# A change to a kernel

A Trainium2 kernel in Tile. Each change is traced through the code before it is run; then its result is given, and at the end why.

## The inputs

From the reference program:

~~~python
D_MODEL = 1024
BATCH = 1
SEQ = 1024
DEPTH = 1
CTX_LEN = 256
GRID_W = 64
D_CONV = 1024
CONV_W = 3
N_HEADS = 8
DK = 64
DV = 128
D_MLSTM = N_HEADS * DV
D_FF = 4 * D_MODEL
CHUNK = 128
N_DIR = 2
N_BRANCH = 2
EPS = 1e-6
STATE_SPLITS = (N_HEADS * DK, D_MLSTM, N_DIR * N_HEADS, N_DIR * N_HEADS)
REST_SPLITS = (N_HEADS * DK, D_MLSTM, D_CONV, D_CONV, D_CONV, N_BRANCH * D_MODEL)
COL_SPLITS = STATE_SPLITS + REST_SPLITS
D_IN = sum(COL_SPLITS)
N_STATE_COLS = sum(STATE_SPLITS)
COL_OFFSETS = tuple(np.cumsum(COL_SPLITS)[:-1].tolist())
STATE_OFFSETS = tuple(np.cumsum(STATE_SPLITS)[:-1].tolist())
F_GATE_OFFSET = N_HEADS * DK + D_MLSTM + N_DIR * N_HEADS
kernel_name = "hybrid_conv_mlstm_prefix_dit"
_drawn_inputs = setup_inputs
def setup_inputs(seed: int = 0) -> dict:
    key = jax.random.key(seed)
    ks = jax.random.split(key, 20)
    def nrm(k, shape, s):
        return jax.random.normal(k, shape, jnp.float32) * s
    b_in = nrm(ks[7], (DEPTH, D_IN), 0.02)
    b_in = b_in.at[:, F_GATE_OFFSET:F_GATE_OFFSET + N_DIR * N_HEADS].add(
        jnp.tile(jnp.linspace(3.0, 6.0, N_HEADS), N_DIR))
    return {
        "x": nrm(ks[0], (BATCH, SEQ, D_MODEL), 1.0),
        "c": nrm(ks[1], (BATCH, D_MODEL), 1.0),
        "ctx": nrm(ks[2], (BATCH, CTX_LEN, D_MODEL), 1.0),
        "c_ctx": nrm(ks[3], (D_MODEL,), 1.0),
        "w_mod": nrm(ks[4], (DEPTH, D_MODEL, 6 * D_MODEL), 0.5 * D_MODEL ** -0.5),
        "b_mod": nrm(ks[5], (DEPTH, 6 * D_MODEL), 0.02),
        "norm1_w": 1.0 + nrm(ks[6], (DEPTH, D_MODEL), 0.02),
        "w_in": nrm(ks[8], (DEPTH, D_MODEL, D_IN), D_MODEL ** -0.5),
        "b_in": b_in,
        "conv_w": nrm(ks[9], (DEPTH, CONV_W, D_CONV), 0.5),
        "mlstm_norm_w": 1.0 + nrm(ks[10], (DEPTH, D_MLSTM), 0.02),
        "w_conv_out": nrm(ks[11], (DEPTH, D_CONV, D_MODEL), D_CONV ** -0.5),
        "w_mlstm_out": nrm(ks[12], (DEPTH, D_MLSTM, D_MODEL), D_MLSTM ** -0.5),
        "w_out": nrm(ks[13], (DEPTH, D_MODEL, D_MODEL), D_MODEL ** -0.5),
        "norm2_w": 1.0 + nrm(ks[14], (DEPTH, D_MODEL), 0.02),
        "w_ff1": nrm(ks[15], (DEPTH, D_MODEL, D_FF), D_MODEL ** -0.5),
        "w_ff2": nrm(ks[16], (DEPTH, D_FF, D_MODEL), D_FF ** -0.5),
        "final_norm_w": 1.0 + nrm(ks[17], (D_MODEL,), 0.02),
    }
def setup_inputs(seed=0):
    import zlib
    import numpy as np
    out = dict(_drawn_inputs(seed))
    spreads = {}
    factors = {'ctx': 24.792,
     'c_ctx': 27.344,
     'norm1_w': 6.798,
     'mlstm_norm_w': 64.0,
     'norm2_w': 48.784,
     'final_norm_w': 8.045,
     'w_mlstm_out': 3.082}
    for name, (base, spread) in spreads.items():
        noise = np.random.default_rng([zlib.crc32(name.encode()), seed]).standard_normal(out[name].shape)
        drawn = base * np.exp(spread * noise) if base else spread * noise
        out[name] = __import__('jax').numpy.asarray(drawn.astype(out[name].dtype))
    for name, factor in factors.items():
        out[name] = (out[name] * factor).astype(out[name].dtype)
    return out
~~~

## The kernel

This version passes the check below. Parts that the changes do not touch are left out, as marked.

~~~python
from contextlib import ExitStack
import concourse.bass as bass
import concourse.tile as tile
from concourse import mybir
from concourse._compat import with_exitstack
F32 = mybir.dt.float32
F32R = mybir.dt.float32r
AF = mybir.ActivationFunctionType
ALU = mybir.AluOpType
PSUM = bass.MemoryType.PSUM
P = 128
D = 1024
KT = 8
T = 1024
TT = 8
NCTX = 2
H = 8
NF = 32
EPS = 1e-6
NPG = 37
NPG2 = 4
PUMP = 1300.0
F32N = (1, 2, 3, 4, 5, 8)
LO_G = (1, 4, 5, 6, 9, 11, 12, 15)
ORDER = (
# ... lines 26 to 32 left out
MOD_RATE = 0.16
YC = 448
U_K, U_Q, U_O, U_X, U_GC, U_GB, U_MA, U_MB = 0, 4, 8, 16, 24, 32, 40, 48
NUNIT = 56
COLS = {}
# ... lines 38 to 41 left out
NCOL = _off
CST = {}
# ... lines 44 to 49 left out
NCST = _off
@with_exitstack
def tile_block(ctx: ExitStack, tc: tile.TileContext, x, cx, w_mod1, w_mod, w_v0, w_v, w_unit, w_conv, w_mls, w_o, w_f1, w_f2, cols_d, rows_d, cst_d, out):
# ... lines 53 to 55 left out
        def __init__(self, e):
            self.e = e
        def __getattr__(self, name):
            f = getattr(self.e, name)
            def call(*a, **kw):
                i = f(*a, **kw)
                if pinned[0]:
                    tc.keep_in_program_order(i)
                return i
            return call
    V, A, G, PE, SY = Engine(nc.vector), Engine(nc.scalar), Engine(nc.gpsimd), Engine(nc.tensor), nc.sync
    cpool = ctx.enter_context(tc.tile_pool(name="cpool", bufs=1))
    dpool = ctx.enter_context(tc.tile_pool(name="dpool", bufs=1, space=bass.MemoryType.DRAM))
    pg = ctx.enter_context(tc.tile_pool(name="pg", bufs=NPG))
    ws = ctx.enter_context(tc.tile_pool(name="ws", bufs=2))
    def store(dst, src):
        nc.gpsimd.dma_start(dst, src)
    def dma(dst, src, pin=True):
        i = SY.dma_start(dst, src)
        if pin:
            tc.keep_in_program_order(i)
    uid = [0]
    def nm(s):
        uid[0] += 1
        return f"{s}_{uid[0]}"
    def page(shape, dt=F32, name="pg"):
        return pg.tile(shape, dt, tag="pg", name=nm(name))
    def half(name):
        return ws.tile([P, 512], F32, tag="half", name=nm(name), bufs=4)
    cols = cpool.tile([P, NCOL], F32, name="cols")
    cst0 = cpool.tile([P, NCST0], F32, name="cst0")
    cst1 = page([P, NCST - NCST0], name="cst1")
    def col(name, i=0, n=1):
        o = COLS[name][0] + i
        return cols[:, o : o + n]
    def C(name):
        o, n = CST[name]
        if o < NCST0:
            return cst0[:, o : o + n]
        return cst1[:, o - NCST0 : o - NCST0 + n]
    ident, flip = C("ident"), C("flip")
    mask = C("mask").rearrange("p (d t) -> p d t", d=2)
    def split(src, hi, lo, eng_hi=None, eng_lo=None, pin=False):
        p, pinned[0] = pinned[0], pinned[0] or pin
        V.tensor_copy(hi, src) if eng_hi is V else A.activation(hi, src, AF.Copy)
        (eng_lo or G).tensor_tensor(lo, src, hi.bitcast(F32), op=ALU.subtract)
        pinned[0] = p
    def load_w_now(src, eng_lo=None, eng_hi=None):
        n = 1024
        st = ws.tile([P, n], F32, tag="wst", name=nm("wst"))
        dma(st, src, pin=False)
        hi = ws.tile([P, n], F32R, tag="whi", name=nm("whi"))
        lo = ws.tile([P, n], F32R, tag="wlo", name=nm("wlo"))
        split(st, hi, lo, eng_hi, eng_lo)
        return hi, lo
    stream, ready = [], []
    def fetch(n=1):
        while stream and len(ready) < n:
            ready.append(load_w_now(*stream.pop(0)))
    def take():
        fetch(1)
        w = ready.pop(0)
        fetch(1)
        return w
    pumps = []
    credit = [0.0]
    def pump_one():
        while pumps:
            try:
                next(pumps[0])
                return
            except StopIteration:
                pumps.pop(0)
    def pump(ns):
        credit[0] += ns
        while credit[0] >= PUMP:
            credit[0] -= PUMP
            pump_one()
    def keep(f):
        def call(*a, **kw):
            p, pinned[0] = pinned[0], True
            f(*a, **kw)
            pinned[0] = p
        return call
    def drain():
        while pumps:
            pump_one()
    dma(cols, cols_d)
    ps_es = ExitStack()
    wm = ps_es.enter_context(tc.tile_pool(name="wm", bufs=2))
    psg = ctx.enter_context(tc.tile_pool(name="psg", bufs=3, space=PSUM))
    psm = ps_es.enter_context(tc.tile_pool(name="psm", bufs=1, space=PSUM))
    psg2, turn = [], [0]
    def bank(tag="g"):
        if tag == "g":
            pool = psg
            if psg2:
                pool = (psg, psg2[0])[turn[0] % 8 > 2]
                turn[0] += 1
            return pool.tile([P, 512], F32, tag="g", name=nm("psg"))
        return psm.tile([P, 512], F32, tag=tag, name=nm("ps" + tag), bufs=2 if tag == "o" else 1)
    sig = cpool.tile([P, 16], F32, name="sig")
    A.activation(sig, col("c2", 0, 16), AF.Sigmoid)
    sil = cpool.tile([P, 8, 2], F32, name="sil")
    V.tensor_tensor(sil, col("c2", 0, 16).rearrange("p (v k) -> p k v", v=2), sig.rearrange("p (v k) -> p k v", v=2), op=ALU.mult)
    silr = cpool.tile([P, 8, 4], F32R, name="silr")
    V.tensor_copy(silr[:, :, 0:2], sil)
    V.tensor_tensor(silr[:, :, 2:4], sil, silr[:, :, 0:2].bitcast(F32), op=ALU.subtract)
    sil4 = cpool.tile([P, 8, 4], F32, name="sil4")
    V.memset(sil4, 0.0)
    V.tensor_copy(sil4[:, :, 0:2], sil)
    eps_c = cpool.tile([P, 1], F32, name="eps_c")
# ... lines 168 to 170 left out
    def wide(st, eng_hi=None, eng_lo=None):
        hi, lo = page([P, 1024], F32R, "whi"), page([P, 1024], F32R, "wlo")
        split(st, hi, lo, eng_hi, eng_lo, pin=True)
        return hi, lo
    def load_wide(src, **kw):
        st = page([P, 1024], name="wst")
        dma(st, src)
        return wide(st, **kw)
    def load_wide_s(src, **kw):
        st = ws.tile([P, 1024], F32, tag="wst", name=nm("wst"))
        dma(st, src)
        return wide(st, **kw)
    dma(cst0, cst_d[:, :NCST0])
    def rstd_of(xt, scratch):
        ss = ws.tile([P, 1], F32, tag="ss", name=nm("ss"))
        keep(A.activation)(scratch, xt, AF.Square, accum_out=ss)
        sd = ws.tile([P, 1], F32, tag="sd", name=nm("sd"))
        A.activation(sd, ss, AF.Sqrt, bias=eps_c, scale=1.0 / D)
        rs = ws.tile([P, 1], F32, tag="rs", name=nm("rs"))
        V.reciprocal(rs, sd)
        return rs
    def transposed(tiles, k):
        b = bank(("m0", "o", "m1", "o")[k % 4])
        for j, t in enumerate(tiles):
            PE.transpose(b[:, j * P : (j + 1) * P], xs[t][:, k * P : (k + 1) * P], ident)
        return b[:, : len(tiles) * P]
    comb = ws.tile([4, 2], F32, tag="comb", name="comb", bufs=1)
# ... lines 198 to 200 left out
    mod1 = cpool.tile([P, 2, 2, 8], F32, name="mod1")
    bmod1 = col("bmod", 0, 16).rearrange("p (s k) -> p s k", s=2)
    def mod_load(n):
        w = page([P, 1024], name="wmod")
        dma(w, w_mod1[n // 2, n % 2])
        if n in F32N:
            return [(sil4, w)]
        hi, lo = [page([P, 1024], F32R, t_) if n % 2 else ws.tile([P, 1024], F32R, tag=t_, name=nm(t_)) for t_ in ("whi", "wlo")]
        A.activation(hi, w, AF.Copy)
        lows["o", n] = lambda: (G if n in LO_G else V).tensor_tensor(lo, w, hi.bitcast(F32), op=ALU.subtract)
        return [(silr, hi), (silr, lo)]
    def mod_rows(k):
        b = bank("o")[0:4, 0:256]
        for n in (2 * k, 2 * k + 1):
            ops = loads.pop(n)
            for j in range(4):
                for i, (a, w_) in enumerate(ops):
                    PE.matmul(b, a[:, 4 * (n % 2) + j, :], w_[:, j * 256 : j * 256 + 256], start=n % 2 == 0 and j == 0 and i == 0, stop=n % 2 == 1 and j == 3 and i == len(ops) - 1)
        return b
    def mod_cols(k, r):
        for s_ in range(2):
            PE.matmul(mcol[:, 4 * k + 2 * s_ : 4 * k + 2 * s_ + 2], r[:, s_ * P : (s_ + 1) * P], comb, start=True, stop=True)
        V.tensor_tensor(mod1[:, :, :, k], mcol[:, 4 * k : 4 * k + 4].rearrange("p (s v) -> p v s", s=2), bmod1[:, :, k][:, None, :].to_broadcast([P, 2, 2]), op=ALU.add)
        V.tensor_scalar(mod1[:, :, 1, k], mod1[:, :, 1, k], 1.0, col("n1", k), op0=ALU.add, op1=ALU.mult)
    hh_ = [page([P, T], F32R, "hh") for _ in range(KT)]
    hl_ = [page([P, T], F32R, "hl") for _ in range(KT)]
    def modulate(src, hi, sh, sc, i, keep=None):
        tmp = keep if keep is not None else half("mtmp")[:, : src.free_size()]
        if i % 2 and keep is None:
            A.activation(tmp, src, AF.Identity, bias=sh, scale=sc)
        else:
            V.tensor_scalar(tmp, src, sc, sh, op0=ALU.mult, op1=ALU.add)
        if hi is not None:
            A.activation(hi, tmp, AF.Copy)
        return tmp
    def modulate_split(src, hi, lo, sh, sc, i, keep=None):
        tmp = modulate(src, hi, sh, sc, i, keep)
        if hi is not None:
            (G if i % 2 else V).tensor_tensor(lo, tmp, hi.bitcast(F32), op=ALU.subtract)
    def cs_(k):
        return slice((k % 4) * 256, (k % 4) * 256 + 256)
    PASS = ((0, 0), (0, 1), (1, 0))
    def gemm_unit(w, act, rate=1.0):
        o = [bank(), bank()]
        for hf in range(2):
            for k in range(KT):
                for i, (a, b) in enumerate(PASS):
                    PE.matmul(o[hf], w[a][:, k * P : (k + 1) * P], act[b][k][:, hf * 512 : hf * 512 + 512], start=k == 0 and i == 0, stop=k == KT - 1 and i == 2)
                pump(650 * rate)
        return o
    hT = (hh_, hl_)
    def gemm_k(w, act, hf, o, k):
        for i, (a, b) in enumerate(PASS):
            for w_, o_ in zip(w, o):
                PE.matmul(o_, w_[a][:, k * P : (k + 1) * P], act[b][k][:, hf * 512 : hf * 512 + 512], start=k == 0 and i == 0, stop=k == KT - 1 and i == 2)
    def gemm_half(w, act, hf, o):
        for k in range(KT):
            gemm_k(w, act, hf, o, k)
    kb8 = cpool.tile([P, 4], F32, name="kb8")
    V.tensor_scalar(kb8, col("unit_b", U_K, 4), 0.125, None, op0=ALU.mult)
    def evac_k(p, kT, o, hf):
        A.activation(kT[:, hf * 512 : hf * 512 + 512], o, AF.Identity, bias=kb8[:, p : p + 1], scale=0.125)
    def evac_q(p, q2, o, hf):
        for hh in range(2):
            for dd in range(2):
                A.activation(
                    q2[hf][dd * 64 : dd * 64 + 64, hh, :], o[hh * 64 : hh * 64 + 64, :],
                    AF.Identity, bias=col("unit_b", U_Q + p)[hh * 64 : hh * 64 + 64, :],
                )
# ... lines 270 to 280 left out
    gb = wm.tile([P, 32], F32, name="gb", bufs=1)
    dma(gb, rows_d[0:1, 1024:1056].to_broadcast([P, 32]))
    gz = wm.tile([P, 2, 160], F32, tag="e", name="gz", bufs=3)
    def v_out(p):
        vb = wm.tile([P, 256], F32, tag="vb", name=nm("vb"), bufs=1)
        dma(vb, rows_d[0:1, p * 256 : p * 256 + 256].to_broadcast([P, 256]), pin=p == 0)
        va = [page([P, 2, 4, 129], name="va") for _ in range(2)]
        vc = wm.tile([P, 2, 2, 129], F32, tag="vc", name=nm("vc"), bufs=1)
        for t_ in (*va, vc):
            G.memset(t_[:, :, :, 128:129], 1.0)
        return va, vc, vb
    def load_v0(i):
        kn = min(3, KT - 3 * i)
        st = ws.tile([P, 1024], F32, tag="wst", name=nm("v0s"))[:, :864].rearrange("p (k n) -> p k n", n=288)
        dma(st[:, :kn, :], w_v0[:, 3 * i : 3 * i + kn, :])
        hi, lo = [ws.tile([P, 3, 288], F32R, tag=t_, name=nm(t_)) if i < 2 else page([P, 3, 288], F32R, t_) for t_ in ("whi", "wlo")]
        A.activation(hi[:, :kn, :], st[:, :kn, :], AF.Copy)
        lows["b", i] = lambda: V.tensor_tensor(lo[:, :kn, :], st[:, :kn, :], hi[:, :kn, :].bitcast(F32), op=ALU.subtract)
        return [(hi[:, k, :], lo[:, k, :]) for k in range(kn)]
    def begin_v(p):
        wts = []
        fetch(2)
        for _ in range(2):
            hi, lo = [w.rearrange("p (k n) -> p k n", n=256) for w in ready.pop(0)]
            wts += [(hi[:, k, :], lo[:, k, :]) for k in range(4)]
            fetch(1)
        return *v_out(p), wts, 256
    def chunk_v(p, c, vs):
        _, _, _, wts, n = vs
        o = bank()
        for k in range(KT):
# ... lines 312 to 316 left out
            for i, (a, b) in enumerate(((0, 0), (0, 1), (1, 0))):
                PE.matmul(o[:, :n], acts[a], wts[k][b], start=k == 0 and i == 0, stop=k == KT - 1 and i == 2)
            if k % 4 == 3:
                pump(1300)
        return o
    def chunk_out(p, c, vs, o):
        va, vc, vb, _, _ = vs
        dst = va[c // 4][:, :, c % 4, 0:128] if c < 8 else vc[:, :, c - 8, 0:128]
        V.tensor_tensor(dst, o[:, 0:256].rearrange("p (h v) -> p h v", h=2), vb.rearrange("p (h v) -> p h v", h=2), op=ALU.add)
        if p == 0:
            for i in range(2):
                gd_ = (gz[:, i, 0:128].rearrange("p (d c h) -> p d c h", d=2, c=8)[:, :, c] if c < 8 else gz[:, i, 128:160].rearrange("p (d c h) -> p d c h", d=2, c=2)[:, :, c - 8])
                s_ = slice(i * 16, i * 16 + 16)
                V.tensor_tensor(gd_, o[:, 256 + i * 16 : 272 + i * 16].rearrange("p (d h) -> p d h", d=2), gb[:, s_].rearrange("p (d h) -> p d h", d=2), op=ALU.add)
    def proj_v(p):
        vs = begin_v(p)
        for c in (8, 9, 0, 1, 2, 3, 4, 5, 6, 7):
            chunk_out(p, c, vs, chunk_v(p, c, vs))
            if c == 5:
                fetch(1)
        return vs[:2]
    def proj_k(p):
# ... lines 339 to 346 left out
        for k in range(KT):
            for i, (a, b) in enumerate(PASS):
                PE.matmul(o[:, :256], w[a][:, k * P : (k + 1) * P], (hch, hcl)[b][k // 4][:, cs_(k)], start=k == 0 and i == 0, stop=k == KT - 1 and i == 2)
        pump(2600)
        A.activation(kcT, o[:, :256], AF.Identity, bias=kb8[:, p : p + 1], scale=0.125)
        return kT, kcT
    def proj_q(p):
        q2 = [page([P, 2, 512], name="q2") for _ in range(2)]
        o = gemm_unit(take(), hT)
        for hf in range(2):
            evac_q(p, q2, o[hf], hf)
        return q2
    gt = {n_: cpool.tile([P, 160 if n_ == "a" else 128], F32, name="gt_" + n_) for n_ in ("a", "wk", "gd")}
    ga = gt["a"]
    gv = {n_: t_[:, 0:128].rearrange("p (d c h) -> p d c h", d=2, c=8) for n_, t_ in gt.items()}
    wkc = cpool.tile([P, 2, 2, 8], F32, name="wkc")
    md = cpool.tile([P, 8, 8], F32, name="md")
    hsT = [None] * H
    nmd = dpool.tile([2, P, P], F32, name="nmd")
    nmv = nmd.rearrange("i (d c h) t -> i d c h t", d=2, c=8)
    def gates():
        IF = cst1[:, 0:256]
# ... lines 369 to 372 left out
        def small(n):
            i = next(i for i in range(3) if used[i] + n <= 1024)
            used[i] += n
            return sm[i][:, used[i] - n : used[i]]
# ... lines 377 to 417 left out
        at = small(128)
# ... lines 419 to 474 left out
    wqz = [wm.tile([P, 2, 2, 128], F32, name=f"wqz{i}", bufs=1) for i in range(2)]
    for t_ in wqz:
        G.memset(t_, 0.0)
    def mlstm(p, va, vc, kT, kcT, q2):
        h0 = 2 * p
        cs = [page([P, 2, 4, 129], name="cs") for _ in range(2)]
        def C_(t, c):
            return t[c // 4][:, :, c % 4, :]
        def weighted_k(src, wk):
            kt_ = bank("u")
            PE.transpose(kt_[:, 0:128], src, ident)
            kw = wm.tile([P, 2, 2, 64], F32, tag="kw", name=nm("kw"))
            V.tensor_tensor(
                kw, kt_[:, 0:128].rearrange("p (h k) -> p h k", h=2)[:, :, None, :].to_broadcast([P, 2, 2, 64]),
                wk.rearrange("p d h -> p h d")[:, :, :, None].to_broadcast([P, 2, 2, 64]), op=ALU.mult)
            return kw.rearrange("p h d k -> p h (d k)")
# ... lines 491 to 509 left out
        def prep(c):
            e = wm.tile([P, 2, 2, 128], F32, tag="e", name=nm("e"), bufs=3)
            dma(e, nmv[0, :, c, h0 : h0 + 2, :].unsqueeze(0).to_broadcast([P, 2, 2, 128]), pin=False)
            w = wm.tile([P, 2, 128], F32, tag="w", name=nm("w"))
# ... lines 514 to 524 left out
        def scores(c, e):
            sd = []
            for hh in range(2):
                lo_ = slice(hh * 64, hh * 64 + 64)
                mt = bank(("m0", "m1")[hh])
                PE.matmul(mt[:, 0:128], kT[lo_, c * P : (c + 1) * P], q2[c // 4][lo_, hh, (c % 4) * P : (c % 4) * P + P], start=True, stop=True)
                sdt = wm.tile([P, 2, 128], F32, tag="sdt", name=nm("sdt"), bufs=3)
                keep(V.tensor_tensor)(sdt, mt[:, None, 0:128].to_broadcast([P, 2, 128]), e[:, :, hh], op=ALU.mult)
                sd.append(sdt)
            return sd
# ... lines 535 to 545 left out
        ssq = wm.tile([P, 2, 8], F32, tag="ssq", name=nm("ssq"), bufs=2)
        for c in range(8):
# ... lines 548 to 561 left out
            for hh in range(2):
                o2 = ots[hh][:, 0:258].rearrange("p (d v) -> p d v", d=2)
                dn = wm.tile([P, 2], F32, tag="dn", name=nm("dn"))
                V.tensor_tensor(dn, o2[:, :, 128], gv["gd"][:, :, c, h0 + hh], op=ALU.max)
                V.scalar_tensor_tensor(dn, o2[:, :, 128], -1.0, dn, op0=ALU.mult, op1=ALU.max)
                rcp = wm.tile([P, 2], F32, tag="rcp", name=nm("rcp"))
# ... lines 568 to 571 left out
                sq = wm.tile([P, 128], F32, tag="sq", name=nm("sq"), bufs=1)
# ... lines 573 to 594 left out
    TILES = (range(4), range(4, 8), range(8, 10))
    def feat(g, k):
        v, sl = (0, slice(g * 512, g * 512 + 512)) if g < 2 else (1, cs_(k))
        hi, lo = (hh_[k], hl_[k]) if g < 2 else (hch[k // 4], hcl[k // 4])
        return hi[:, sl], lo[:, sl], mod1[:, v, 0, k : k + 1], mod1[:, v, 1, k : k + 1]
    def load(t):
        xs[t] = page([P, D], name="x")
        dma(xs[t], x[t * P : (t + 1) * P, :] if t < 8 else cx[(t - 8) * P : (t - 7) * P, :])
    def square(t):
        xh = page([P, D], name="xh")
        ss = ws.tile([P, 1], F32, tag="ss", name=nm("ss"))
        A.activation(xh, xs[t], AF.Square, accum_out=ss)
        sd = ws.tile([P, 1], F32, tag="sd", name=nm("sd"))
        A.activation(sd, ss, AF.Sqrt, bias=eps_c, scale=1.0 / D)
        made["h", t] = xh, sd
    def hat(t):
        xh, sd = made.pop(("h", t))
        rs = ws.tile([P, 1], F32, tag="rs", name=nm("rs"))
        V.reciprocal(rs, sd)
        V.tensor_scalar(xh, xs[t], rs, None, op0=ALU.mult)
        xs[t] = xh
    def item(i):
# ... lines 617 to 647 left out
        elif op == "w":
            st = ws.tile([P, 1024], F32, tag="wst", name=nm("wst"))
# ... lines 650 to 681 left out
    def evac2(o, f):
        for hf in range(2):
            f(o[hf], slice(hf * 512, hf * 512 + 512))
# ... lines 685 to 690 left out
        def f(b, s):
            sg = half("sg")
            A.activation(sg, b, AF.Sigmoid, bias=col("unit_b", U_O + h))
            V.tensor_tensor(sg, sg, hsT[h][:, s], op=ALU.mult)
            split(sg, hi[:, s], lo[:, s], eng_lo=V)
# ... lines 696 to 701 left out
    B = (Bh, Bl)
    ps_es.close()
    psg2.append(ctx.enter_context(tc.tile_pool(name="psg2", bufs=5, space=PSUM)))
    pg2 = ctx.enter_context(tc.tile_pool(name="pg2", bufs=NPG2))
    def page2(shape, dt=F32, name="pg2"):
        return pg2.tile(shape, dt, tag="pg2", name=nm(name))
    def gated(mu, act, n, f, rate=0.0):
        om = gemm_unit(take(), hT, rate)
        sg = [half("sg") for _ in range(2)]
        for hf in range(2):
            A.activation(sg[hf], om[hf], AF.Sigmoid, bias=col("unit_b", mu + n))
        oy = gemm_unit(take(), act, rate)
        for hf in range(2):
            f(oy[hf], sg[hf], slice(hf * 512, hf * 512 + 512))
    m2 = cpool.tile([P, 4, 8], F32, name="m2")
    ones_r = pg2.tile([P, P], F32R, tag="ones", name="ones_r", bufs=1)
    V.tensor_copy(ones_r, C("ones"))
    def mod_rest():
        for s in range(4):
            acc = page([P, D], name="macc")
            for k in range(KT):
                st = pg2.tile([P, D], F32, tag="mst", name=nm("mst"), bufs=1)
# ... lines 724 to 743 left out
    def grow(s, bs=None):
        g = page([P, D], name="grow")
        for hf in range(2):
            b = bs[hf] if bs else bank()
            for k in range(4):
                PE.transpose(b[:, k * P : (k + 1) * P], m2[:, s, 4 * hf + k : 4 * hf + k + 1].to_broadcast([P, P]), ident)
            A.copy(g[:, hf * 512 : hf * 512 + 512], b)
        return g
# ... lines 752 to 758 left out
    def split_a():
        hi, lo = page([P, T], F32R, "Ah"), page([P, T], F32R, "Al")
        split(Af.pop(0), hi, lo)
        Ah.append(hi)
        Al.append(lo)
# ... lines 764 to 784 left out
        def f(b, sg, s):
            V.tensor_tensor(sg, b, sg, op=ALU.mult)
            G.tensor_tensor(t2[n][:, s], t2[n][:, s], sg, op=ALU.add)
        gated(U_MA, (Ah, Al), n, f)
    Mp = {}
    for hf in range(2):
        for n in range(KT):
            if n % 2 == 0:
                Mp[hf, n // 2] = page([P, 2, 512], F32R, "Mh"), page([P, 2, 512], F32R, "Ml")
            hi, lo = Mp[hf, n // 2]
            split(t2[n][:, hf * 512 : hf * 512 + 512], hi[:, n % 2], lo[:, n % 2], eng_lo=V if n % 2 else G)
    g1 = grow(0)
    x1 = [None] * TT
    x1s = dpool.tile([TT, P, D], F32, name="x1s")
    f0 = [page([P, 2, 512], name="f0") for _ in range(4)]
    f1 = []
    ops = {}
    def feat2(fs, k):
        return fs[k // 2][:, k % 2, :]
    def part(i, k):
        return ops[i, k]
    def operand(i, src, later=False, **kw):
        todo = []
        for k in range(0, 4, 2):
            hi, lo = page([P, 2, 512], F32R, "oh"), page([P, 2, 512], F32R, "ol")
            for j in range(2):
                ops[i, k + j] = hi[:, j, :], lo[:, j, :]
                todo.append(lambda k=k, j=j: split(src(k + j), *part(i, k + j), eng_lo=V, **({n: e[j] for n, e in kw.items()})))
                if not later:
                    todo.pop(0)()
        return todo
    def out_proj(tg, hf, besides=()):
        s_ = slice(hf * 512, hf * 512 + 512)
        bs = [bank() for _ in range(4)]
        for q in range(4):
            w = take()
            for kk in range(2):
                k = 2 * q + kk
                for j, b in enumerate(bs):
                    t = 4 * tg + j
                    for i, (a_, w_) in enumerate(PASS):
                        PE.matmul(b, Mp[tg, k // 2][a_][:, k % 2, j * P : (j + 1) * P], w[w_][:, kk * 512 : kk * 512 + 512], start=k == 0 and i == 0, stop=k == KT - 1 and i == 2)
            if besides:
                besides[q]()
        for j, b in enumerate(bs):
            t = 4 * tg + j
            tmp = half("otmp")
            keep(V.tensor_tensor)(tmp, b, g1[:, s_], op=ALU.mult)
            (G if j % 2 else V).tensor_tensor(x1[t][:, s_], x1[t][:, s_], tmp, op=ALU.add)
    def norm2(tg):
        hats = []
        for t in range(4 * tg, 4 * tg + 4):
            xh = page([P, D], name="xh")
            rs = rstd_of(x1[t], xh)
            V.tensor_scalar(xh, x1[t], rs, None, op0=ALU.mult)
            hats.append(xh)
            store(x1s[t], x1[t])
        return hats
    def h2_feature(hats, fs, k, b, e=None):
        for j, xh in enumerate(hats):
            PE.transpose(b[:, j * P : (j + 1) * P], xh[:, k * P : (k + 1) * P], ident)
        sh, sc = m2[:, 1, k : k + 1], m2[:, 2, k : k + 1]
        if k >= 4 or e is A:
            A.activation(feat2(fs, k), b, AF.Identity, bias=sh, scale=sc)
        else:
            V.tensor_scalar(feat2(fs, k), b, sc, sh, op0=ALU.mult, op1=ALU.add)
    def load_x1(tg):
        for t in range(4 * tg, 4 * tg + 4):
            x1[t] = page2([P, D], name="x1") if t < NPG2 else page([P, D], name="x1")
            dma(x1[t], x[t * P : (t + 1) * P, :])
    NP = NF // 2
    EARLY = 3
    fq = [dpool.tile([NP, P, n], F32, name=f"fq{i}") for i, n in enumerate((512, 1024, 1024, 1024))]
    raw, aw = {}, {}
    homes = {}
    def home(n_, i, n, make, dt=F32, shape=(P, 1024)):
        if (n_, i % n) not in homes:
            homes[n_, i % n] = make(list(shape), dt, n_)
        return homes[n_, i % n]
    def in_ws(shape, dt, name):
        return ws.tile(shape, dt, tag=name, name=nm(name))
    def in_mst(shape, dt, name):
        return pg2.tile(shape, dt, tag="mst", name=nm(name), bufs=1)
    def load_row(p, n, own=False):
        if p >= EARLY:
            st = home("wst" if p % 2 else "wst2", n >= NP, 2, (lambda s_, d_, n_: in_ws(s_, d_, "wst")) if p % 2 else page)
        else:
            st = page([P, 1024], name="wst") if own else in_ws([P, 1024], F32, "wst")
        dma(st, w_f1[n], pin=False)
        raw.setdefault(p, []).append(st)
    def load_pair(p):
        for n in (p, p + NP):
            load_row(p, n)
    L, R = slice(0, 512), slice(512, 1024)
    def first_row(p):
        hi, lo = [home(t_, p, 2, in_ws, F32R) if p >= EARLY else page([P, 1024], F32R, t_) for t_ in ("whi", "wlo")]
        split(raw[p][0], hi, lo, eng_lo=V)
        aw[p, "a"] = hi, lo
    def sums(p):
        a, c = raw.pop(p)
        V.tensor_tensor(a[:, L], a[:, L], c[:, L], op=ALU.subtract)
        V.tensor_tensor(c[:, L], c[:, L], c[:, R], op=ALU.add)
        V.tensor_tensor(c[:, R], c[:, R], a[:, L], op=ALU.subtract)
        V.tensor_tensor(a[:, R], a[:, R], c[:, R], op=ALU.subtract)
        aw[p, "f"] = c, a
    def second_block(p):
        c = raw[p][1]
        t = home("a22", p, 2, page, F32R, (P, 2, 512)) if p else page([P, 2, 512], F32R, "a22")
        split(c[:, R], t[:, 0], t[:, 1], eng_lo=V)
        aw[p, "d"] = t[:, 0], t[:, 1]
    def sums_row(p, i):
        n_ = ("s12", "s34")[i]
        if p == 1:
            hi, lo = in_ws([P, 1024], F32R, "whi"), in_ws([P, 1024], F32R, "wlo")
        else:
            hi, lo = [home(t_, i, 2, page2, F32R) for t_ in ("sh", "sl")]
        split(aw[p, "f"][i], hi, lo, eng_lo=V)
        aw[p, n_] = hi, lo
    def second_row(p):
        for i in range(2):
            sums_row(p, i)
    FACTOR = {1: ("a", 0, "B11"), 2: ("a", 4, "B21"), 3: ("s34", 4, "B22"), 4: ("d", 0, "T4"), 5: ("s12", 0, "T1"), 6: ("s12", 4, "T2"), 7: ("s34", 0, "T3")}
    def product(p, m, o, more=False, last=True):
        n_, k0, b_ = FACTOR[m]
        w = aw[p, n_]
        for k in range(4):
            act = part(b_, k)
            for i, (a, b) in enumerate(PASS):
                keep(PE.matmul)(o, w[a][:, (k0 + k) * P : (k0 + k + 1) * P], act[b], start=not more and k == 0 and i == 0, stop=last and k == 3 and i == 2, skip_group_check=True)
    load_x1(0)
    out_proj(0, 0)
    load_x1(1)
    out_proj(0, 1)
    for n in (0, NP):
        load_row(0, n, own=True)
    hats = norm2(0)
    out_proj(1, 0, (lambda: first_row(0), lambda: load_row(1, 1, own=True), lambda: second_block(0), lambda: (sums(0), second_row(0))))
    for k in range(KT):
        h2_feature(hats, f0, k, bank())
    load_row(1, 1 + NP, own=True)
    load_row(2, 2, own=True)
    out_proj(1, 1, (
        lambda: (first_row(1), second_block(1)),
        lambda: operand("B11", lambda k: feat2(f0, k), eng_hi=(A, V)),
        lambda: (first_row(2), raw.pop(2), sums(1)),
        lambda: operand("B21", lambda k: feat2(f0, 4 + k), eng_hi=(A, V)),
    ))
    pinned[0] = True
    hats = norm2(1)
    fb = [bank() for _ in range(8)]
    fturn = [0]
    def fbank():
        fturn[0] += 1
        return fb[(fturn[0] - 1) % 8]
    us, xb, wb, fc, fd, after = {}, {}, {}, {}, {}, {}
    def m1(p):
        xb[p] = fbank()
        product(p, 1, xb[p])
        us[p] = half("u2")
        A.copy(us[p], xb[p])
    def m2_(p):
        product(p, 2, xb[p], more=True)
        fc[p] = home("fc", p, 2, page) if p >= EARLY else page([P, 1024], name="fc")
        A.activation(fc[p][:, L], xb.pop(p), AF.Relu)
    def m6(p):
        y = fbank()
        product(p, 6, y)
        V.tensor_tensor(us[p], y, us[p], op=ALU.add)
    def m7(p):
        wb[p] = fbank()
        product(p, 7, wb[p])
    def m5(p):
        z, c = fbank(), fc[p]
        product(p, 5, z)
        fd[p] = home("fd", 0, 1, page) if p >= EARLY - 1 else page([P, 1024], name="fd")
        V.tensor_tensor(c[:, R], z, us[p], op=ALU.add)
        V.tensor_tensor(fd[p][:, R], wb[p], c[:, R], op=ALU.add)
    def m3(p):
        v, c = fbank(), fc[p]
        product(p, 3, v)
        V.tensor_tensor(c[:, R], v, c[:, R], op=ALU.add)
        A.activation(c[:, R], c[:, R], AF.Relu)
        A.activation(c, c, AF.Square)
        store(fq[0][p], c[:, L])
    def m4(p):
        w_, c, d = wb.pop(p), fc.pop(p), fd.pop(p)
        product(p, 4, w_, more=True)
        after[p] = w_, c, d
    def end_d(p):
        w_, c, d = after[p]
        V.tensor_tensor(d[:, L], w_, us.pop(p), op=ALU.add)
        A.activation(d, d, AF.Relu)
        A.activation(d, d, AF.Square)
        store(fq[1][p], d)
    def end_f(p):
        _, c, d = after.pop(p)
        g_, h_ = home("f12", 0, 1, page), home("f34", 0, 1, in_mst)
        V.tensor_tensor(g_[:, L], c[:, R], d[:, R], op=ALU.add)
        V.tensor_tensor(g_[:, R], g_[:, L], c[:, L], op=ALU.subtract)
        store(fq[2][p], g_)
        V.tensor_tensor(h_[:, L], c[:, L], c[:, R], op=ALU.subtract)
        V.tensor_tensor(h_[:, R], d[:, L], g_[:, R], op=ALU.subtract)
        store(fq[3][p], h_)
    for p in range(EARLY):
        m1(p)
    m2_(0)
    f1 += [page([P, 2, 512], name="f1") for _ in range(4)]
    t2f = [page([P, 2, 512], name="t2f") for _ in range(2)]
    b12, b22, t1, t4, t2_ = (lambda k: feat2(f1, k)), (lambda k: feat2(f1, 4 + k)), (lambda k: feat2(f0, k)), (lambda k: feat2(f0, 4 + k)), (lambda k: feat2(t2f, k))
    parts_ = operand("T2", t2_, later=True)
    for k in range(4):
        for j in (k, 4 + k):
            h2_feature(hats, f1, j, fb[EARLY + (2 * k + j // 4) % (8 - EARLY)], A)
        V.tensor_tensor(t1(k), b12(k), t1(k), op=ALU.subtract)
        V.tensor_tensor(t2_(k), b22(k), t1(k), op=ALU.subtract)
        if k:
            parts_.pop(0)()
    parts_.pop(0)()
    load_row(2, 2)
    load_row(2, 2 + NP)
    m2_(1)
    m2_(2)
    sums_row(1, 0)
    for k in range(4):
        V.tensor_tensor(b12(k), b22(k), b12(k), op=ALU.subtract)
    operand("T3", b12)
    m6(0)
    sums_row(1, 1)
    m6(1)
    m7(0)
    operand("T1", t1)
    m7(1)
    operand("B22", b22)
    m5(0)
    for k in range(4):
        V.tensor_tensor(t4(k), t4(k), t2_(k), op=ALU.subtract)
    m5(1)
    operand("T4", t4)
    second_block(2)
    sums(2)
    m3(0)
    sums_row(2, 0)
    sums_row(2, 1)
    load_pair(3)
    m3(1)
    m4(0)
    end_d(0)
    end_f(0)
    m4(1)
    X, Y = fb[0:4], fb[4:8]
    SRC = {1: (0, 0), 2: (1, 0), 4: (1, 1), 5: (2, 0), 6: (2, 1), 7: (3, 0), 3: (3, 1)}
    wq = {}
    def quarter(q, k, dst=None):
        if dst is None:
            if k % 2 == 0:
                wq[q, k // 2] = page([P, 2, 512], name="wq")
            dst = wq[q, k // 2][:, k % 2, :]
        r = (k + NP * (q // 2)) * P
        dma(dst, w_f2[r : r + P, (q % 2) * 512 : (q % 2) * 512 + 512])
    def wblock(q, k):
        return wq[q, k // 2][:, k % 2, :]
    def ring(n_, i, dt, n=4):
        return home("2" + n_, i, n, lambda s_, d_, _: (in_ws if i % n < 2 else page)(s_, d_, n_), dt)
    steps = [(m, k) for m in (1, 5, 2, 6, 7, 3, 4) for k in range(NP)]
    sums2, made2 = {}, {}
    def gather(i):
        m, k = steps[i]
        st = ring("wst", i, F32, 6)
        t_, h_ = SRC[m]
        dma(st[:, L], fq[t_][k][:, h_ * 512 : h_ * 512 + 512])
        b = st[:, R]
        if m == 1:
            quarter(0, k)
            b = wblock(0, k)
        elif m == 5:
            quarter(1, k, b)
            V.tensor_tensor(wblock(0, k), b, wblock(0, k), op=ALU.subtract)
            b = wblock(0, k)
        elif m == 2:
            quarter(2, k, b)
        elif m == 6:
            quarter(3, k)
            V.tensor_tensor(wblock(0, k), wblock(3, k), wblock(0, k), op=ALU.subtract)
            b = wblock(0, k)
        elif m == 7:
            quarter(1, k, b)
            V.tensor_tensor(b, wblock(3, k), b, op=ALU.subtract)
        elif m == 3:
            b = wblock(3, k)
        else:
            quarter(2, k, b)
            V.tensor_tensor(b, b, wblock(0, k), op=ALU.subtract)
        sums2[i] = st, b
    def prepare(i):
        m, k = steps[i]
        st, b = sums2.pop(i)
        hi, lo = ring("whi", i, F32R), ring("wlo", i, F32R)
        if m in (2, 7, 4):
            split(st, hi, lo, eng_lo=V)
        else:
            split(st[:, L], hi[:, L], lo[:, L], eng_lo=V)
            split(b, hi[:, R], lo[:, R], eng_lo=V)
        made2[i] = hi, lo
    def step(i, ts, o, more):
        m, k = steps[i]
        ab = made2[i]
        for j in ts:
            for n_, (a, b) in enumerate(PASS):
                keep(PE.matmul)(o[j], ab[a][:, j * P : (j + 1) * P], ab[b][:, R], start=not more and k == 0 and n_ == 0, stop=k == NP - 1 and n_ == 2, skip_group_check=True)
    CUT = 288
    last_banks = Y[2][:, :CUT], Y[3][:, : 512 - CUT]
    def last_tile(i, c):
        m, k = steps[i]
        ab = made2[i]
        cols_ = slice(512, 512 + CUT) if c == 0 else slice(512 + CUT, 1024)
        for n_, (a, b) in enumerate(PASS):
            keep(PE.matmul)(last_banks[c], ab[a][:, 3 * P : 4 * P], ab[b][:, cols_], start=k == 0 and n_ == 0, stop=k == NP - 1 and n_ == 2, skip_group_check=True)
    AHEAD = 3
    def four(name):
        t = [page2([P, 2, 512], name=name) for _ in range(2)]
        return [t[j // 2][:, j % 2, :] for j in range(4)]
    def gated_sum(t, s, o, u=None):
        tmp = []
        def first():
            tmp.append(half("ftmp"))
            V.tensor_tensor(tmp[0], o, u if u is not None else g2[:, s], op=ALU.add if u is not None else ALU.mult)
        steps_ = [first]
        if u is not None:
            steps_.append(lambda: V.tensor_tensor(tmp[0], tmp[0], g2[:, s], op=ALU.mult))
        steps_.append(lambda: V.tensor_tensor(x1[t][:, s], x1[t][:, s], tmp[0], op=ALU.add))
        return steps_
    def load_rows(ts):
        for t in ts:
            x1[t] = page([P, D], name="x1")
            dma(x1[t], x1s[t])
    def finish(t):
        y = page([P, D], name="y")
        rs = rstd_of(x1[t], y)
        V.scalar_tensor_tensor(y, x1[t], rs, fw, op0=ALU.mult, op1=ALU.mult)
        store(out[t * P : (t + 1) * P, :], y)
    for p in range(2, NP):
        n = p + 1 if p + 1 < NP else None
        if n and n + 1 < NP:
            load_pair(n + 1)
        if p < EARLY:
            first_row(n)
            second_block(n)
        end_d(p - 1)
        if p >= EARLY:
            m1(p)
            end_f(p - 1)
        m6(p)
        if n and p >= EARLY:
            first_row(n)
            second_block(n)
        if p >= EARLY:
            m2_(p)
        if n:
            sums(n)
            if p < EARLY:
                end_f(p - 1)
        else:
            for i in range(AHEAD):
                gather(i)
                prepare(i)
            gather(AHEAD)
        m7(p)
        m5(p)
        if n:
            sums_row(n, 0)
        m3(p)
        if n:
            sums_row(n, 1)
        m4(p)
    end_d(NP - 1)
    LAST = 4
    tail = len(steps) - LAST
    later = []
    for i in range(tail):
        m, k = steps[i]
        if i + AHEAD + 1 < len(steps):
            gather(i + AHEAD + 1)
        prepare(i + AHEAD)
        o = Y if m in (5, 6, 3) else X
        if m == 4:
            step(i, range(3), o, True)
            for c in range(2):
                last_tile(i, c)
        else:
            step(i, range(4), o, m == 2)
        if i == 1:
            end_f(NP - 1)
            ua, ub = four("ua"), four("ub")
        if i == 3:
            g2 = grow(3, Y[0:2])
            fw = page([P, D], name="fw")
            dma(fw, rows_d[0:1, 1056:2080].to_broadcast([P, D]))
        if m == 2 and k == 0:
            load_rows(range(4))
        if m == 6 and k == 8:
            load_rows(range(4, 8))
        for _ in range(2 if m == 3 else 1):
            if later:
                later.pop(0)()
        if k == NP - 1:
            assert not later
            if m == 1:
                for j in range(4):
                    A.copy(ua[j], X[j])
            elif m == 5:
                later += [lambda j=j: V.tensor_tensor(ub[j], Y[j], ua[j], op=ALU.add) for j in range(4)]
            elif m == 2:
                for j in range(4):
                    later += gated_sum(j, L, X[j])
            elif m == 6:
                later += [lambda u=u, j=j: V.tensor_tensor(u[j], Y[j], u[j], op=ALU.add) for j in range(4) for u in (ua, ub)]
            elif m == 7:
                for j in range(4):
                    later += gated_sum(4 + j, R, X[j], ub[j])
                later += gated_sum(7, L, X[3], ua[3])
                for j in range(3):
                    later += gated_sum(4 + j, L, ua[j])
            elif m == 3:
                a, b, c, d = [gated_sum(j, R, Y[j], ub[j]) for j in (2, 3, 0, 1)]
                a.pop(0)()
                b.pop(0)()
                later += a + b + c + d
    prepare(len(steps) - 1)
    for f in later:
        f()
    for j in range(4):
        t = 4 + j
        cuts = (0, 512) if j < 3 else (0, CUT, 512)
        n = len(cuts)
        y, xf = page([P, D], name="y"), page([P, D], name="xf")
        ss = ws.tile([P, 4], F32, tag="ss4", name=nm("ss4"))
        A.activation(y[:, R], x1[t][:, R], AF.Square, accum_out=ss[:, 0:1])
        V.tensor_scalar(ss[:, 0:1], ss[:, 0:1], 1.0 / D, EPS, op0=ALU.mult, op1=ALU.add)
        G.tensor_tensor(xf[:, R], x1[t][:, R], fw[:, R], op=ALU.mult)
        for c in range(1, n):
            s = slice(cuts[c - 1], cuts[c])
            w = cuts[c] - cuts[c - 1]
            for i in range(tail, len(steps)):
                if j < 3:
                    step(i, (j,), X, True)
                else:
                    last_tile(i, c - 1)
            tmp = half("ftmp")[:, :w]
            V.tensor_tensor(tmp, X[j] if j < 3 else last_banks[c - 1], g2[:, s], op=ALU.mult)
            V.tensor_tensor(x1[t][:, s], x1[t][:, s], tmp, op=ALU.add)
            A.activation(y[:, s], x1[t][:, s], AF.Square, accum_out=ss[:, c : c + 1])
            if c + 1 < n:
                V.tensor_scalar(ss[:, c : c + 1], ss[:, c : c + 1], 1.0 / D, ss[:, c - 1 : c], op0=ALU.mult, op1=ALU.add)
            V.tensor_tensor(xf[:, s], x1[t][:, s], fw[:, s], op=ALU.mult)
        for t_ in ((0, 1), (2,), (3,), ())[j]:
            finish(t_)
        rs = ws.tile([P, 2], F32, tag="rs2", name=nm("rs2"))
        A.activation(rs[:, 0:1], ss[:, n - 1 : n], AF.Sqrt, bias=ss[:, n - 2 : n - 1], scale=1.0 / D)
        V.reciprocal(rs[:, 1:2], rs[:, 0:1])
        yc = YC if t == TT - 1 else D
        A.activation(y[:, :yc], xf[:, :yc], AF.Copy, scale=rs[:, 1:2])
        if yc < D:
            V.tensor_scalar(y[:, yc:], xf[:, yc:], rs[:, 1:2], None, op0=ALU.mult)
        dma(out[t * P : (t + 1) * P, :], y, pin=False)
def _layout(i):
    import numpy as np
    def units(w):
        k, n = w.shape
        return np.ascontiguousarray(w.reshape(KT, P, n // P, P).transpose(2, 1, 0, 3).reshape(n // P, P, KT * P))
    def colv(v):
        return v.reshape(-1, P).T
    w_in, b_in = i["w_in"][0], i["b_in"][0]
    o = {}
    o["x"] = i["x"][0]
    o["cx"] = i["ctx"][0]
    wm_ = i["w_mod"][0]
    o["w_mod1"] = wm_[:, : 2 * D].reshape(2, 4, P, 2, KT, P).transpose(4, 0, 2, 1, 3, 5).reshape(KT, 2, P, 1024)
    o["w_mod"] = wm_[:, 2 * D :]
    wv = w_in[:, 512:1536]
    v0 = np.concatenate([wv[:, 0:256], w_in[:, 1536:1568]], axis=1)
    o["w_v0"] = v0.reshape(KT, P, 288).transpose(1, 0, 2)
    o["w_v"] = wv[:, 256:].reshape(KT, P, 3, 256).transpose(2, 1, 0, 3).reshape(3, P, KT * 256)
    reg = [(0, 512), (1568, 512), (2080, 1024), (3104, 1024), (4128, 1024), (5152, 1024), (6176, 2048)]
    o["w_unit"] = units(np.concatenate([w_in[:, s : s + n] for s, n in reg], axis=1))
    o["w_conv"] = units(i["w_conv_out"][0])
    o["w_mls"] = units(i["w_mlstm_out"][0])
    o["w_o"] = i["w_out"][0].reshape(4, 2, P, 2, 512).transpose(3, 0, 2, 1, 4).reshape(2, 4, P, 1024)
    o["w_f1"] = units(i["w_ff1"][0])
    o["w_f2"] = i["w_ff2"][0]
    bm = i["b_mod"][0].reshape(6, D)
    parts = {
        "unit_b": colv(np.concatenate([b_in[s : s + n] for s, n in reg])),
        "n1": colv(i["norm1_w"][0]), "n2": colv(i["norm2_w"][0]), "mn": colv(i["mlstm_norm_w"][0]),
        "cw": colv(i["conv_w"][0].reshape(-1)),
        "bmod": colv(bm.reshape(-1)),
        "c2": np.concatenate([colv(i["c"][0]), colv(i["c_ctx"])], axis=1),
    }
    o["cols"] = np.concatenate([parts[n] for n in COLS], axis=1)
    o["rows"] = np.concatenate([b_in[512:1568], i["final_norm_w"]])[None, :]
    r = np.arange(P)
    eye = np.eye(P)
    d_, c_, h_ = r // 64, (r // 8) % 8, r % 8
    j_ = np.where(d_ == 0, c_, 7 - c_)
    s, t = r[:, None], r[None, :]
    dh = np.arange(16)
    rc = np.arange(32)
    def rows128(a):
        return np.concatenate([a, np.zeros((P - a.shape[0], a.shape[1]))], axis=0)
    sel = (d_ * 8 + h_)[:, None] == dh[None, :]
    selc = ((rc // 16) * 8 + rc % 8)[:, None] == dh[None, :]
    comb = np.zeros((P, 2))
    comb[[0, 2], 0] = 1
    comb[[1, 3], 1] = 1
    cst = {
        "ident": eye, "ident2": eye, "flip": eye[::-1], "dsel": (d_[:, None] == d_[None, :]) * 1.0,
        "t2": (r[:, None] % 64 == np.arange(64)[None, :]) * 1.0,
        "tri": np.concatenate([s <= t, s >= t], axis=1) * 1.0,
        "e": (j_[:, None] == np.arange(8)[None, :]) * 1.0,
        "sel": sel * 1.0, "selt": rows128(sel.T * 1.0), "selc": rows128(selc * 1.0), "selct": rows128(selc.T * 1.0),
        "ec": rows128(((rc // 8) % 2)[:, None] == np.arange(2)[None, :]),
        "mask": np.concatenate([np.where(s <= t, 0.0, -3e38), np.where(s >= t, 0.0, -3e38)], axis=1),
        "comb": comb, "ones": np.ones((P, P)),
    }
    o["cst"] = np.concatenate([cst[n] for n in CST], axis=1).astype(np.float32)
    return {k: np.ascontiguousarray(v) for k, v in o.items()}
def kernel(**inputs):
    import numpy as _np
    import concourse.bacc as _bacc
    import concourse.tile as _tile
    from concourse import mybir as _mybir
    from concourse.bass_utils import run_bass_kernel_spmd as _run
    nc = _bacc.Bacc("TRN2", target_bir_lowering=False, num_devices=1)
    arrays, args = {}, []
    for name, a in _layout({k: _np.asarray(v) for k, v in inputs.items()}).items():
        arrays[f"in_{name}_dram"] = a
        args.append(nc.dram_tensor(f"in_{name}_dram", a.shape, _mybir.dt.from_np(a.dtype), kind="ExternalInput").ap())
    args.append(nc.dram_tensor("out_0_dram", (T, D), F32, kind="ExternalOutput").ap())
    with _tile.TileContext(nc) as tc:
        tile_block(tc, *args)
    r = _run(nc, [arrays], core_ids=[0])
    return r.results[0]["out_0_dram"].reshape(1, T, D)
~~~

## The check

Each version is built for the chip and then run in the instruction-level simulator with its race detector on. The run must end, and the outputs must be finite and agree with the reference within bounds. A version can fail by a data race, a semaphore race, a deadlock, NaN or inf, wrong values, a read of memory that it has not written, or a refusal by the build. The simulator fills memory that was never written with NaN and refuses most reads of bytes that still belong to an earlier tile. Tile gives a tile its slot at its first write; tiles of one tag take their slots in the order in which the code first writes them, while other ready work may be reordered; a deadlock over slots is found when the kernel is built.

## Change 1, to the kernel above

~~~diff
--- before.py
+++ after.py
@@ -987,7 +987,6 @@
         store(fq[3][p], h_)
     for p in range(EARLY):
         m1(p)
-    m2_(0)
     f1 += [page([P, 2, 512], name="f1") for _ in range(4)]
     t2f = [page([P, 2, 512], name="t2f") for _ in range(2)]
     b12, b22, t1, t4, t2_ = (lambda k: feat2(f1, k)), (lambda k: feat2(f1, 4 + k)), (lambda k: feat2(f0, k)), (lambda k: feat2(f0, 4 + k)), (lambda k: feat2(t2f, k))
@@ -1002,12 +1001,13 @@
     parts_.pop(0)()
     load_row(2, 2)
     load_row(2, 2 + NP)
-    m2_(1)
-    m2_(2)
     sums_row(1, 0)
     for k in range(4):
         V.tensor_tensor(b12(k), b22(k), b12(k), op=ALU.subtract)
+    m2_(0)
+    m2_(1)
     operand("T3", b12)
+    m2_(2)
     m6(0)
     sums_row(1, 1)
     m6(1)
@@ -1022,14 +1022,13 @@
     operand("T4", t4)
     second_block(2)
     sums(2)
+    sums_row(2, 0)
     m3(0)
-    sums_row(2, 0)
     sums_row(2, 1)
     load_pair(3)
     m3(1)
     m4(0)
     end_d(0)
-    end_f(0)
     m4(1)
     X, Y = fb[0:4], fb[4:8]
     SRC = {1: (0, 0), 2: (1, 0), 4: (1, 1), 5: (2, 0), 6: (2, 1), 7: (3, 0), 3: (3, 1)}
@@ -1134,6 +1133,8 @@
             m1(p)
             end_f(p - 1)
         m6(p)
+        if p < EARLY:
+            end_f(p - 2)
         if n and p >= EARLY:
             first_row(n)
             second_block(n)
~~~

### Trace

1. The hunks in order.
 - Hunk 1: `m2_(0)` leaves its place before `f1`. It touches `xb[0]` (`fb[0]`), `aw[0,"a"]`, B21 and a `pg` page for `fc[0]`.
 - Hunk 2: `m2_(0)`, `m2_(1)` go before `operand("T3", b12)` and `m2_(2)` after it.
 - Hunk 3: `sums_row(2, 0)` moves ahead of `m3(0)` (home `sh`/`sl` 0), and `end_f(0)` is dropped.
 - Hunk 4: at p = 2, `end_f(p - 2)`, that is `end_f(0)`, follows `m6(2)`. It touches `after[0]`, homes `f12` (tag `pg`) and `f34` (tag `mst`), `fq[2]`, `fq[3]`.

2. Is `xb[0]` overwritten during the longer gap? `m1(0..2)` take `fb[0]`, `fb[1]`, `fb[2]`. `h2_feature` uses `fb[EARLY + (...) % (8 - EARLY)]`, banks 3 to 7. `m2_` calls no `fbank`, and `m6(0)` takes `fb[3]`, after all three `m2_`. The open partial sums keep their banks, and no `start` falls in banks 0 to 2 in between. Closed.

3. Are the `m2_` operands still intact? `first_row(0..2)` uses `page(...)` because p < EARLY, so `aw[p,"a"]` are separate pages. B21 is filled in `out_proj(1, 1, ...)`. `sums_row(1, 0)` writes `ws` tiles, not those. Closed.

4. Does `sums_row(2, 0)` overwrite something that `m3(0)` reads? Its home is `("sh", 0)`, which holds p = 0's `s12`. FACTOR gives `s12` to products 5 and 6; `m6(0)` and `m5(0)` precede it, and Tile orders the overwrite after those reads. `m3(0)` reads `s34`, home index 1, rewritten only by `sums_row(2, 1)` after it. Closed.

5. Does `end_f(0)` find its entry? `m4(0)` sets `after[0]`; `end_d(0)` reads without popping; `end_f(0)` pops it, then `end_f(1)` pops `after[1]`. The names resolve, and the stores to `fq` rows 0 still precede their later loads. What remains is the lifetime of `fc[0]` and `fd[0]`.

6. Page count where `f1` and T2 are made; tag `pg` has `NPG = 37` slots. Live: f0 4, `aw[0..2,"a"]` 6, a22 of p = 0 and 1 is 2, raw[1] 2, B11 4, B21 4, hats 4: 26. Adding f1 4 and t2f 2 gives 32, and T2 brings 36 at most; its second pair comes after the hats' last read. The late `m2_(0)` costs one net page and still fits.

7. Page count through the operands. After `operand("T4", t4)` starts: six earlier operands 24, a22 of p = 0, 1 is 2, fc 3, fd 2, f0[2], f0[3] 2, plus T4's 4: 37 at most, agreeing with `NPG`. f0 then goes: 35. `second_block(2)` makes home `("a22", 0)`: 36. `m4(0)` is the last reader of p = 0's own a22: 35.

8. What does 35 consist of? Seven operands of 4 pages, 28; the two a22 homes; `fc[0]`, `fc[1]`, `fc[2]`; `fd[0]`, `fd[1]`. The operands serve every later p and `fc[2]` waits for `end_f(2)`. Before the change, `end_f(0)` came here: `f12` made 36, then `fc[0]` and `fd[0]` went, leaving 34.

9. After the change, the loop at p = 2 has n = 3 and calls `load_pair(4)`. For p = 4, `home("wst2" ...)` has maker `page` as `p % 2` is 0, with two keys (`n >= NP` false and true): two new pages, 37. `first_row(3)` uses `in_ws`, and `second_block(3)` reuses home `("a22", 1)`. `end_d(1)` and `m6(2)` free no page.

10. Then `end_f(0)` needs a first write of `f12`: `home("f12", 0, 1, page)`. That is page 38 of 37. Could one be free? `fc[0]` and `fd[0]` are read by `end_f(0)` itself, part of it after the `g_` writes; `fc[1]` and `fd[1]` wait for `end_f(1)`, which uses the same `f12` home. The `wst2` homes are reused in later trips. The DMAs into `wst2` are unpinned, but first writes within one tag follow code order, so `f12` cannot overtake them. No release can precede the allocation.

11. Forecast: the PSUM, operand and overwrite questions close, while the slot count fails on every schedule. The `f12` page waits for a slot that only work behind it can free, a cycle that the build should report as a deadlock.

Verdict before the run: it deadlocks (chance of passing: 4 in 100).

### Result

The version deadlocked.

~~~text
DeadlockException: Deadlock detected!
Tile f12_1649_9991 (needed by I-9993, InstTensorTensor from kernel.py::61) is waiting for a slot of tag 'pg' of pool 'pg' (bufs=37); all of that tag's slots are held by a22_1557_9416, a22_1642_9889, fc_1619_9723, fc_1620_9737, fc_1625_9763, fd_1636_9855, fd_1637_9874, oh_1561_9449, oh_1563_9455, oh_1570_9523, oh_1572_9529, oh_1611_9639, oh_1613_9641, oh_1621_9739, oh_1623_9745, oh_1628_9807, oh_1630_9813, oh_1632_9831, oh_1634_9837, oh_1638_9877, oh_1640_9883, ol_1562_9450, ol_1564_9456, ol_1571_9524, ol_1573_9530, ol_1612_9640, ol_1614_9642, ol_1622_9740, ol_1624_9746, ol_1629_9808, ol_1631_9 [cut]
If the tiles on a line above must be live at the same time, raise bufs= for their tag or give some of them another tag.
  line 1323, in kernel: with _tile.TileContext(nc) as tc:
~~~

## Trying a fix

Steps 8 to 10 found it: `f12_1649_9991` is the 38th page against `bufs=37`. The uncut names include two `a22`, three `fc`, two `fd`; the cut hides any `wst2`. A repair must put `load_pair(4)` behind the deferred `end_f(0)`, which frees two pages.

~~~diff
--- before.py
+++ after.py
@@ -1124,5 +1124,5 @@
     for p in range(2, NP):
         n = p + 1 if p + 1 < NP else None
-        if n and n + 1 < NP:
+        if p >= EARLY and n and n + 1 < NP:
             load_pair(n + 1)
         if p < EARLY:
@@ -1136,4 +1136,5 @@
         if p < EARLY:
             end_f(p - 2)
+            load_pair(n + 1)
         if n and p >= EARLY:
             first_row(n)
~~~

At `end_f(0)` 35 pages are live, so `f12` makes 36; `fc[0]` and `fd[0]` then leave 34, and the two `wst2` pages make 36 again. `end_f(1)` frees two more before `m5(2)` asks for its `fd` home. `raw[4]` is first read at p = 3, so the later load is early enough. The remaining risk is a fault hidden behind the deadlock in the moved `m2_` or `sums_row` calls, which looks small. Chance of passing: 92 in 100.

The patched version passed the check.

The run confirms that the deferred `end_f(0)` fits once `load_pair(4)` follows it; the patched version was not run on a chip. The patch cures the fault for the check, with `NPG` still 37 and the change's moves kept. It gives up the early start of the two `w_f1` row loads for p = 4, now behind `m6(2)`. The word "must" above is too strong: the message itself names other ways, more `bufs` or another tag, and neither was tried. The moved `m2_` and `sums_row` calls were not tested alone. Later trips reuse the `f12` home.

## Why change 1 failed

First writes of one tag follow code order, a rule the check states, so a tile written later in the code cannot take a slot before the tiles ahead of it. In the passing kernel `end_f(0)` ran before the loop: `f12` made 36, then two pages left, 34, before `load_pair(4)` asked for its two.

On a chip. The build stops while the instructions are being ordered, so no program exists and nothing reaches a chip.

The trace in hindsight. The forecast was right. Steps 8 to 10 decided it, and they hold; the earlier counts of 36 and 37 in steps 6 and 7 hold as upper limits. The statement in step 10 that unpinned `wst2` DMAs cannot be overtaken is borne out by the build's refusal, and the patched version, which only changes that order, passes. The counts silently leave out the `pg` page `cst1`: whether `ident`, which `grow(3, ...)` still reads later, lies in it depends on left-out lines 44 to 49. The message settles that, since its sorted names go from `a22` to `fc` with no `cst1` between.

To carry over. When a call that frees tiles of a tag is moved later past the first write of another tile of that tag, whether or not `home` makes it, recount the live pages of that tag at the new place, counting pages that only the moved call would free.
